# A change to a kernel

A Trainium2 kernel in raw Bass. Each change is traced through the code before it is run; then its result is given, and at the end why.

## The inputs

From the reference program:

~~~python
D_MODEL = 1024
BATCH = 1
SEQ = 256
DEPTH = 2
GRID_W = 64
CTX_LEN = 256
EPS = 1e-6
MIX_WIDTH = D_MODEL
FOURIER_WIDTH = MIX_WIDTH // 4
N_FOURIER_HEADS = 4
FOURIER_HEAD_DIM = FOURIER_WIDTH // N_FOURIER_HEADS
POOL_WIDTH = MIX_WIDTH // 4
POOL_WINDOWS = (2, 4, 8, 16)
POOL_GROUP_DIM = POOL_WIDTH // len(POOL_WINDOWS)
ATTN_WIDTH = MIX_WIDTH // 2
HEAD_DIM = 128
N_Q_HEADS = ATTN_WIDTH // HEAD_DIM
N_KV_HEADS = 2
Q_PER_KV = N_Q_HEADS // N_KV_HEADS
KV_WIDTH = N_KV_HEADS * HEAD_DIM
ROPE_HALF = HEAD_DIM // 2
ROPE_THETA = 10000.0
Q_BLOCK = 128
F_OFF = 0
P_OFF = F_OFF + FOURIER_WIDTH
Q_OFF = P_OFF + POOL_WIDTH
K_OFF = Q_OFF + ATTN_WIDTH
V_OFF = K_OFF + KV_WIDTH
IN_WIDTH = V_OFF + KV_WIDTH
N_EXPERTS = 16
EC_CAPACITY_FACTOR = 2
EXPERT_FF = D_MODEL
CHUNK = 64
D_RWKV = D_MODEL // 2
RWKV_HEAD = 64
RWKV_HEADS = D_RWKV // RWKV_HEAD
LORA_W = 64
LORA_A = 64
LORA_V = 32
LORA_G = 160
RWKV_GN_EPS = 64e-5
D_MLSTM = D_MODEL // 2
MLSTM_HEADS = 4
CONV_W = 4
def setup_inputs(seed=0):
    out = dict(first_inputs(seed))
    for name, value in second_inputs(seed + 1).items():
        if name != "x":
            out[name + "_2"] = value
    return out
def setup_inputs(seed=0):
    import zlib
    import numpy as np
    out = dict(_drawn_inputs(seed))
    spreads = {}
    factors = {'norm1_g': 6.621,
     'norm2_g': 4.078,
     'q_norm_g': 8.0,
     'k_norm_g': 8.0,
     'rw_w_up_2': 3.898,
     'rw_a0_2': 3.094,
     'rw_k_k_2': 197.382,
     'rw_gn_w_2': 58.832,
     'rw_gn_b_2': 129.879,
     'vres_bias_2': 200.0,
     'ml_conv_b_2': 8.0,
     'ml_i_bias_2': 200.0,
     'ml_norm_w_2': 52.93,
     'ffn1_norm_2': 8.0,
     'rw_k_a_2': 3.926,
     'rw_r_k_2': 4.021,
     'vres_down_2': 8.0,
     'vres_up_2': 8.0,
     'ffn2_norm_2': 8.0}
    for name, (base, spread) in spreads.items():
        noise = np.random.default_rng([zlib.crc32(name.encode()), seed]).standard_normal(out[name].shape)
        drawn = base * np.exp(spread * noise) if base else spread * noise
        out[name] = __import__('jax').numpy.asarray(drawn.astype(out[name].dtype))
    for name, factor in factors.items():
        out[name] = (out[name] * factor).astype(out[name].dtype)
    return out
~~~

## The kernel

This version passes the check below. Parts that the changes do not touch are left out, as marked.

~~~python
from contextlib import ExitStack
import numpy as np
import concourse.bass as bass
from concourse import mybir
F32 = mybir.dt.float32
ALU = mybir.AluOpType
ACT = mybir.ActivationFunctionType
AX = mybir.AxisListType
P = 128
D = 1024
KC = D // P
SEQ = 256
TT = SEQ // P
DEPTH = 2
NE = 16
# ... lines 16 to 23 left out
SPARE, MIXED, ONCE, ROOMY = 6, 7, 8, 9
# ... lines 25 to 29 left out
D_FF = 2816
FC = D_FF // P
# ... lines 32 to 37 left out
    def at(self, n):
        return self.base + n
# ... lines 40 to 51 left out
class Core:
# ... lines 53 to 60 left out
        self.used = sig("weights_used")
# ... lines 62 to 73 left out
        self.scaled = sig("gained_chunk_ready")
        self.squared = sig("chunk_squared")
        self.summed = sig("squares_summed")
        self.mean = sig("mean_square_ready")
        self.turned = sig("mean_square_inverted")
        self.rooted = sig("inverse_rms_ready")
        self.linear = sig("gate_scaled")
        self.first = sig("conditioning_landed")
# ... lines 82 to 103 left out
        self.weighed = sig("head_weights_ready")
        self.headed = sig("head_products")
# ... lines 106 to 111 left out
        self.hturned = sig("heads_turned")
# ... lines 113 to 142 left out
        self.mixed = sig("fourier_pool_products")
        self.mixread = sig("fourier_pool_products_read")
        self.formed = sig("pair_products_formed")
# ... lines 146 to 150 left out
        self.mingled = sig("weight_differences_ready")
        self.smade = sig("token_sums_ready")
        self.copied = sig("partial_products_copied")
        self.joined = sig("products_joined")
        self.hread = sig("turned_hidden_read")
# ... lines 156 to 160 left out
    def end(self):
        for s in self.signals:
            s.base = s.count
    def mark(self, ins, s):
        ins.then_inc(s.h, 1)
        s.count += 1
# ... lines 167 to 176 left out
        for used in range(len(self.tiles) + 1):
# ... lines 178 to 190 left out
    def slot(self, n):
        return self.places[self.home[n]]
    def issue(self, sp, n):
        width, s = self.tiles[n]
        first = width // 2 if n in self.split else width
        sp.dma_start(self.slot(n)[:, 0:first], s[:, 0:first]).then_inc(self.landed[self.home[n]].h, 16)
        if first < width:
            sp.dma_start(self.slot(n)[:, first:width], s[:, first:width]).then_inc(self.rest.h, 16)
# ... lines 199 to 207 left out
    def arrived(self, pe, n):
        pe.wait_ge(self.landed[self.home[n]].h, 16 * self.turn[n])
def bc(ap, axis, n):
    a = ap.unsqueeze(axis)
    shape = list(a.shape)
    shape[axis] = n
    return a.broadcast_to(shape)
class Arrays:
    pass
class Norm:
    def __init__(self, K, X, H, sq, gain, source, eps=EPS):
        self.K, self.X, self.H, self.sq, self.gain, self.source, self.eps = K, X, H, sq, gain, source, eps
        self.fresh, self.given = 0, 0
        self.sum, self.var, self.r = K.tmp[:, 0:SEQ], K.tmp[:, SEQ:2 * SEQ], K.tmp[:, 2 * SEQ:3 * SEQ]
    def refresh(self, v, c):
        K, x = self.K, self.X[:, c, :]
# ... lines 224 to 231 left out
    def scaled_at(self, c):
        return self.K.scaled.at(c + 1 - self.given)
    def gained(self, v, c):
        K = self.K
# ... lines 236 to 242 left out
    def vector_gained(self, v):
        K = self.K
        for c in range(2):
            K.mark(v.tensor_scalar(self.H[:, c, :], self.X[:, c, :], self.gain[:, c:c + 1], None, ALU.mult), K.scaled)
        v.wait_ge(K.scaled.h, K.scaled.count)
# ... lines 248 to 261 left out
        K = self.K
# ... lines 263 to 265 left out
    def vector_sum(self, v, st, here=True):
        K, sq = self.K, self.sq
# ... lines 268 to 272 left out
    def tensor_mean(self, pe, bank):
        K = self.K
        pe.wait_ge(K.summed.h, K.summed.at(1))
        K.mark(pe.matmul(K.PS[:, bank, 0:SEQ], K.ones, self.sum, start=True, stop=True), K.mean)
    def vector_turn(self, v, st, bank):
        K = self.K
        v.wait_ge(K.mean.h, K.mean.at(1))
        st(v.tensor_scalar(self.var, K.PS[:, bank, 0:SEQ], 1.0 / D, self.eps, ALU.mult, ALU.add))
        K.mark(v.reciprocal(self.r, self.var), K.turned)
    def scalar_root(self, a_):
        K = self.K
        a_.wait_ge(K.turned.h, K.turned.at(1))
        K.mark(a_.activation(self.r, self.r, ACT.Sqrt), K.rooted)
    def ready(self, eng):
        eng.wait_ge(self.K.rooted.h, self.K.rooted.at(1))
def ada_product(K, pe, sil, n, bank):
    w = K.slot(n).rearrange("p (k f) -> p k f", k=KC)
    for k in range(KC):
        for j in range(4):
            m = pe.matmul(K.PS[32 * j:32 * j + 32, bank, 0:P], sil[:, k, :], w[:, k, j * P:(j + 1) * P], start=k == 0, stop=k == KC - 1,
                          skip_group_check=True, tile_position=(0, 32 * j))
# ... lines 294 to 298 left out
def heads_project_stage(K, R, H, n, ada, bias, gain, ga, sil, cT, squares, rows, groups, loads, zero, x, sizes, gains, sq, turned, stat, first):
    nc, n0, tiles = K.nc, K.eaten, len(groups)
# ... lines 301 to 311 left out
    with nc.Block() as block:
# ... lines 313 to 335 left out
        def rotate(pe, h0, count):
            for j in range(count):
                pe.wait_ge(K.scaled.h, K.scaled.at(h0 + j + 1))
# ... lines 339 to 342 left out
        def _(pe):
# ... lines 344 to 354 left out
            def sums_turned():
                pe.wait_ge(K.sumread.h, K.sumread.at(1))
                for t in range(4):
                    m = pe.matmul(K.PS[:, TOKEN, t:t + 1], K.tmp[:, t * P:(t + 1) * P], K.ones[:, 0:1], start=t == 0, stop=t == 3,
                                  skip_group_check=True)
# ... lines 360 to 407 left out
            for t in range(1, tiles):
                K.arrived(pe, n1 + t)
                w = K.slot(n1 + t).rearrange("p (k f) -> p k f", k=KC)
                for job in groups[t]:
# ... lines 412 to 415 left out
                    elif job[0] == "p":
                        pe.wait_ge(K.dve.h, K.dve.at(jobs.index(("a", job[1])) + 1))
# ... lines 418 to 434 left out
                    if c == 13:
                        pe.wait_ge(K.rooted.h, K.rooted.at(1))
# ... lines 437 to 444 left out
        def _(a_):
            def row(place):
                K.mark(a_.activation(rows[:, place * P:(place + 1) * P], K.PS[:, ADA + place % 2, 0:P], ACT.Copy), K.rowread)
            if first:
                a_.wait_ge(K.first.h, K.first.count)
# ... lines 450 to 454 left out
            def root():
# ... lines 456 to 480 left out
            a_.wait_ge(K.turned.h, K.turned.at(1))
            K.mark(a_.activation(stat[:, 0:nc_], stat[:, 32:32 + nc_], ACT.Sqrt), K.rooted)
        @block.vector
        def _(v):
            st = Steps(v, K.dve_order)
            def rotary(h0, count):
                v.wait_ge(K.scaled.h, K.scaled.at(h0 + count))
# ... lines 488 to 497 left out
            v.wait_ge(K.summed.h, K.summed.at(1))
            K.mark(v.tensor_copy(K.tmp[:, 0:512], K.PS[:, SCALE, :]), K.sumread)
            v.wait_ge(K.summed.h, K.summed.at(2))
# ... lines 501 to 516 left out
            for c, job in enumerate(jobs):
# ... lines 518 to 527 left out
                if c == 9:
                    v.wait_ge(K.mean.h, K.mean.at(1))
# ... lines 530 to 545 left out
def attention_stage(K, q, k, v_, jobs, prob, probT, stat, rms, mix, sil, rows, NA, sums, fp, pt, W, scr, streams):
    nc, n0 = K.nc, K.eaten
# ... lines 548 to 554 left out
    def scale(i):
        h, qt, k0, kt = jobs[i]
        at = h * (q.shape[2] // P) + qt
# ... lines 558 to 564 left out
    with nc.Block() as block:
        @block.tensor
        def _(pe):
# ... lines 568 to 573 left out
            def piece(j):
# ... lines 575 to 577 left out
                if j < 2:
                    pe.wait_ge(K.turned.h, K.turned.at(1))
# ... lines 580 to 647 left out
        def _(v):
            def piece_read(j):
                s, step, bank = j // 8, j % 8, K.PS[:, 6 + j % 2, :]
                here = slice(s * SEQ, (s + 1) * SEQ)
                v.wait_ge(K.mixed.h, K.mixed.at(j + 1))
# ... lines 653 to 670 left out
            for i in range(n):
# ... lines 672 to 682 left out
                if i == NA:
                    v.wait_ge(K.mean.h, K.mean.at(1))
# ... lines 685 to 690 left out
            v.wait_ge(K.turned.h, K.turned.at(1))
            v.wait_ge(K.mixread.h, K.mixread.at(8 * streams))
        @block.scalar
        def _(a_):
# ... lines 695 to 701 left out
            def normalized(i):
                kt = jobs[i][3]
                a_.wait_ge(K.dve.h, inverted(i))
                K.mark(a_.activation(prob[:, i % 2, 0:kt * P], prob[:, i % 2, 0:kt * P], ACT.Copy,
                                     scale=stat[:, i, 3:4]), K.act2)
# ... lines 707 to 719 left out
def gather(pe, M, S, g, piece, bank):
    s, half = piece // 2, piece % 2
    for c in range(4):
        for t in range(TT):
            m = pe.matmul(bank[:, c * P:(c + 1) * P], M.Htm[:, s * TT + t, (4 * half + c) * P:(4 * half + c + 1) * P],
                          M.selr[g % 2][:, (t * S + s) * P:(t * S + s + 1) * P], start=c + t == 0, stop=c == 3 and t == TT - 1,
                          skip_group_check=True)
    return m
def expert_columns(M, g, piece, bank):
    s, half = piece // 2, piece % 2
# ... lines 730 to 744 left out
def mix_route_stage(K, mix, R, streams, ada, norm2, bias, sil, rows, wr, wr2, M):
    nc, n0, S = K.nc, K.eaten, streams
    n, nt = S * SEQ, S * TT
    shift, scale, gate2 = ada[:, 24:32, :], ada[:, 32:40, :], ada[:, 40:48, :]
# ... lines 749 to 752 left out
    low = K.tmp[0:2, 112:112 + NE]
# ... lines 754 to 760 left out
    def index(t):
        return (t % TT) * S + t // TT
    with nc.Block() as block:
# ... lines 764 to 767 left out
        def _(pe):
            def side(c):
                if c == 0:
                    K.all_loaded(pe)
                    pe.wait_ge(K.scaled.h, K.scaled.at(S))
                pe.wait_ge(K.fresh.h, K.fresh.at(S * (c + 1)))
                if c >= 2:
                    pe.wait_ge(K.act2.h, K.act2.at(c - 1))
                for t in range(nt):
                    m = pe.transpose(K.PS[:, 4 + c % 2, t * P:(t + 1) * P], R[:, c, t * P:(t + 1) * P], K.ident)
                K.mark(m, K.turned)
                if c % together == together - 1:
                    for d in range(c - together + 1, c + 1):
                        for s in range(S):
                            g = 32 * (S * (d % together) + s)
                            m = pe.matmul(LG[g:g + 32, 0:SEQ], wr2[:, s, d, :], R[:, d, s * SEQ:(s + 1) * SEQ], start=d < together,
                                          stop=d >= KC - together, skip_group_check=True, tile_position=(0, g))
                    if c == KC - 1:
                        K.mark(m, K.scored)
            for c in range(KC):
# ... lines 788 to 796 left out
                if c == 0:
                    for k in range(KC):
                        m = pe.matmul(PR[0:2, 400:400 + NE], shift[:, k, :], wr[:, k, :], start=k == 0, stop=k == KC - 1,
                                      skip_group_check=True)
# ... lines 801 to 819 left out
            for i in range(TT):
                m = pe.matmul(PR[0:S * NE, i * P:(i + 1) * P], aff[:, i * S * NE:(i + 1) * S * NE], K.ident, start=i == 0, stop=i == TT - 1,
                              skip_group_check=True)
# ... lines 823 to 836 left out
        def _(a_):
            st = Steps(a_, K.act_order)
            for c in range(KC):
                a_.wait_ge(K.turned.h, K.turned.at(c + 1))
# ... lines 841 to 865 left out
        def _(v):
# ... lines 867 to 881 left out
            for c in range(KC):
# ... lines 883 to 890 left out
                if c == 0:
                    v.wait_ge(K.mean.h, K.mean.at(1))
# ... lines 893 to 899 left out
            v.wait_ge(K.first.h, K.first.at(1))
# ... lines 901 to 908 left out
            v.wait_ge(K.first.h, K.first.at(2))
# ... lines 910 to 912 left out
            v.wait_ge(K.mean.h, K.mean.at(2))
# ... lines 914 to 921 left out
            v.wait_ge(K.mean.h, K.mean.at(3))
# ... lines 923 to 933 left out
def moe_stage(K, M, R, ga, shift, gate, streams, layer, loads, squares):
    n0, S = K.eaten, streams
    hs, hT = M.hs, M.hT
    TURNED, GIVEN = 2, 6
    def first(e):
# ... lines 939 to 954 left out
    with K.nc.Block() as block:
# ... lines 956 to 963 left out
        def _(pe):
# ... lines 965 to 982 left out
            def down_up(e):
# ... lines 984 to 987 left out
                for k in range(KC):
# ... lines 989 to 991 left out
                    if k == 6 and n + 1 in K.split:
                        pe.wait_ge(K.rest.h, 16 * (layer + 1))
# ... lines 994 to 1052 left out
        def _(a_):
# ... lines 1054 to 1057 left out
            def act_hidden(e):
                for hf in range(2):
                    a_.wait_ge(K.used.h, first(e) + 2 + hf + 1)
# ... lines 1061 to 1085 left out
        def _(v):
# ... lines 1087 to 1102 left out
            for e in range(NE + 1):
# ... lines 1104 to 1107 left out
                for g, bank in turns(e):
                    v.wait_ge(K.rooted.h, K.rooted.at(g + 1))
# ... lines 1110 to 1132 left out
    at, out = 0, {}
# ... lines 1134 to 1142 left out
def block1(K, T, second_block, layers=DEPTH):
    nc, A = K.nc, K.work
    R = K.R.rearrange("p (k t) -> p k t", k=KC)
    H = K.H.rearrange("p (k t) -> p k t", k=KC)
# ... lines 1147 to 1149 left out
    K.ga2 = ga2
    for layer in range(layers):
# ... lines 1152 to 1154 left out
        vec = K.vec[:, layer * N_VEC1:(layer + 1) * N_VEC1]
# ... lines 1156 to 1204 left out
        M.Y = [K.H[:, 2048 * b:2048 * b + 2048].rearrange("p (s f) -> p s f", s=2) for b in range(2)]
        M.aff, M.codes, M.r = K.small[:, 256:320], K.small[:, 320:384], K.tmp[:, 36:40]
        mix_route_stage(K, mix, R, streams, ada, vc("norm2"), vc("ada_b"), sil, A[:, 10752:10752 + 2 * P].rearrange("p (i f) -> p i f", i=2), wr,
                        scr[:, 0:512].rearrange("p (s k e) -> p s k e", s=2, k=KC), M)
        moe_stage(K, M, R, ga2, ada[:, 24:32, :], ada[:, 40:48, :], streams, layer, second_block if last else [], None if last else squares)
VEC2, N_VEC2 = columns([("ffn1", KC), ("mix", KC), ("mu", 15), ("w0", 4), ("a0", 4), ("k_k", 4), ("k_a", 4), ("r_k", 4), ("gn_w", 4),
                        ("gn_b", 4), ("vres_b", 4), ("conv_w", 32), ("conv_b", 8), ("ml_norm", 4), ("ffn2", KC), ("gates_b", 1),
                        ("final", KC)])
NH = 8
NM = 4
NCH = SEQ // CH
GN_EPS = 64e-5
ML_EPS = 1e-5
EXP_M_HALF = float(np.exp(-0.5))
# ... lines 1219 to 1230 stand in the diff
        w = K.slot(n).rearrange("p (k h f) -> p k h f", k=KC, h=2)
        return w[:, 0:4, 0, :], w[:, 0:4, 1, :], w[:, 4:KC, 0, :], w[:, 4:KC, 1, :]
    def rows(u):
        w = K.slot(n1 + u)[:, 0:2 * D].rearrange("p (c f) -> p c f", c=2)
        return w[:, 0, 0:512], w[:, 0, 512:1024], w[:, 1, 0:512], w[:, 1, 512:1024]
# ... lines 1236 to 1256 stand in the diff
            K.load(sp, loads)
# ... lines 1258 to 1316 stand in the diff
                b11, b12, b21, b22 = rows(u)
                T, n = B.TO[:, u % 3], n1 + u
                if i == M1:
                    K.arrived(pe, n)
                    if u == 5:
                        pe.wait_ge(K.shared.h, K.shared.at(8))
                    a, b = hid[:, 2 * u, t0], b11
                elif i == M2:
                    a, b = hid[:, 2 * u + 1, t0], b21
                elif i == M6:
                    pe.wait_ge(K.mingled.h, weighed(n, 4))
                    if u == 0:
                        pe.wait_ge(K.shared.h, K.shared.at(4))
                    a, b = sums(u, 1), T[:, 1, :]
                elif i == M7:
                    if u == 0:
                        pe.wait_ge(K.joined.h, joined(STEPS - 1, 3))
                    a, b = sums(u, 2), T[:, 0, :]
                elif i == M4:
# ... lines 1336 to 1342 stand in the diff
                return pe.matmul(K.PS[:, BANK[i], :], a, b, start=u == 0, stop=u == STEPS - 1, skip_group_check=True)
            def turn_out(i, bank):
                pe.wait_ge(K.banked.h, K.banked.at(i))
# ... lines 1346 to 1353 stand in the diff
                    m = add(u, i)
                K.mark(m, K.used)
                if u == 0:
                    turn(STEPS - 1)
            for i in (M1, M2, M6, M7, M4, M5, M3):
                for u in range(LATE, STEPS):
                    m = add(u, i)
# ... lines 1361 to 1367 stand in the diff
            m.then_inc(K.used.h, 3)
            K.used.count += 3
            turn_out(3, 3)
            turn_out(4, 2)
        @block.scalar
        def _(a_):
            def copy(j, out, src, product):
# ... lines 1375 to 1414 stand in the diff
            def difference(out, a, b):
                K.mark(v.tensor_tensor(out, a, b, ALU.subtract), K.mingled)
            def settle():
                v.wait_ge(K.mingled.h, K.mingled.count)
            def mingle_begin(n, parts, T):
                b11, b12, b21, b22 = parts
                K.arrived(v, n)
                difference(T[:, 0], b22, b12)
                difference(b12, b12, b11)
            def mingle_end(n, parts, T):
                b11, b12, b21, b22 = parts
                settle()
                difference(T[:, 1], b22, b12)
                settle()
# ... lines 1429 to 1435 stand in the diff
            def mingle_out(u):
                parts = rows(u), B.TO[:, u % 3]
                if u > 2:
                    v.wait_ge(K.used.h, n1 + u - 2)
                mingle_begin(n1 + u, *parts)
                mingle_end(n1 + u, *parts)
            def share(part, a, b):
                pair = hid[:, 2 * a:2 * b, :].rearrange("p (u c) t -> p u c t", c=2)
                a11, a12, a21, a22 = pair[:, :, 0, t0], pair[:, :, 1, t0], pair[:, :, 0, t1], pair[:, :, 1, t1]
                out = B.shares[part]
                K.mark(v.tensor_tensor(out[:, 0], a21, a22, ALU.add), K.shared)
                K.mark(v.tensor_tensor(out[:, 2], a11, a21, ALU.subtract), K.shared)
                v.wait_ge(K.shared.h, K.shared.at(4 * part + 1))
                K.mark(v.tensor_tensor(out[:, 1], out[:, 0], a11, ALU.subtract), K.shared)
                v.wait_ge(K.shared.h, K.shared.at(4 * part + 3))
                K.mark(v.tensor_tensor(out[:, 3], a12, out[:, 1], ALU.subtract), K.shared)
# ... lines 1452 to 1526 stand in the diff
            st(v.tensor_tensor(q, m1, K.PS[:, BANK[M6], :], ALU.add))
            v.wait_ge(K.summed_out.h, K.summed_out.at(4))
            st(v.tensor_tensor(u3, q, K.PS[:, BANK[M7], :], ALU.add))
            v.wait_ge(K.summed_out.h, K.summed_out.at(5))
            combine(c21, u3, K.PS[:, BANK[M4], :], K.banked)
            v.wait_ge(K.summed_out.h, K.summed_out.at(6))
            st(v.tensor_tensor(q, q, K.PS[:, BANK[M5], :], ALU.add))
            combine(c22, u3, K.PS[:, BANK[M5], :], K.banked)
            v.wait_ge(K.turned_out.h, K.turned_out.at(2))
            following.vector_early(v)
            v.wait_ge(K.used.h, n1 + STEPS)
# ... lines 1538 to 1543 left out
    K.eaten += 2 * STEPS
# ... lines 1545 to 1548 left out
def mixer_stage(K, N, Z, QK, loads, A, vc, causal, VF, layer):
    nc, n0, H = K.nc, K.eaten, N.H
    last = len(MIX_ORDER) - 1
    FIRST = (4, 5, 6, 7)
    MEAN = 0
# ... lines 1554 to 1570 left out
    with nc.Block() as block:
# ... lines 1572 to 1576 left out
        def _(pe):
            def scores(h):
                if h >= 1:
                    pe.wait_ge(K.weighed.h, K.weighed.at(h))
# ... lines 1581 to 1587 left out
            def head_out(h):
                pe.wait_ge(K.weighed.h, K.weighed.at(h + 1))
# ... lines 1590 to 1598 left out
            for k in range(KC):
                pe.wait_ge(K.scaled.h, N.scaled_at(k))
# ... lines 1601 to 1683 left out
        def _(a_):
            def delay(j):
                c = moved[j]
                a_.wait_ge(K.read.h, K.read.at(MIX_ORDER.index(c) + 1))
# ... lines 1688 to 1692 left out
            def begin(c):
                a_.wait_ge(K.read.h, K.read.at(MIX_ORDER.index(15 + c) + 1))
# ... lines 1695 to 1728 left out
            a_.wait_ge(K.read.h, K.read.at(MIX_ORDER.index(30) + 1))
# ... lines 1730 to 1756 left out
        def _(v):
# ... lines 1758 to 1773 left out
            def decays(h):
                v.wait_ge(K.scored.h, K.scored.at(h + 1))
                if h >= 2:
                    v.wait_ge(K.headed.h, K.headed.at(h - 1))
# ... lines 1778 to 1784 left out
            def keep(h):
                v.wait_ge(K.headed.h, K.headed.at(h + 1))
# ... lines 1787 to 1798 left out
            den, mean, var = A.den, A.mean, A.var.rearrange("p (i h) -> p i h", h=NM)
            s3 = A.sq.rearrange("p (i h d) -> p i h d", i=TT, h=NM)
            raw = A.hv[:, :, :, HD]
            for p, chunk in enumerate(MIX_ORDER):
# ... lines 1803 to 1876 left out
                if p == 31:
                    v.wait_ge(K.hturned.h, K.hturned.at(1))
# ... lines 1879 to 1929 left out
def out_stage(K, mix, N):
    nc, n0, R = K.nc, K.eaten, N.X
    with nc.Block() as block:
# ... lines 1933 to 1946 left out
        def _(v):
# ... lines 1948 to 1954 left out
            v.wait_ge(K.scaled.h, K.scaled.at(KC))
# ... lines 1956 to 1961 left out
def final_stage(K, N, out):
    PIECES = 2
    per = KC // PIECES
    with K.nc.Block() as block:
        @block.vector
        def _(v):
# ... lines 1968 to 1971 left out
            v.wait_ge(K.fresh.h, N.fresh_at(KC - 1))
# ... lines 1973 to 1987 left out
        def _(sp):
            for i in range(PIECES):
                sp.wait_ge(K.dve.h, K.dve.at(per * (i + 1)))
                sp.dma_start(out[:, i * per:(i + 1) * per, :], N.H[:, i * per:(i + 1) * per, :]).then_inc(K.stored.h, 16)
# ... lines 1992 to 2010 left out
def rwkv_inverse_stage(K, E, Q, R, Kt, Bt, V, LT, MT, RK, RB, Vt, Ktt, Btt, Qtt, X, XT, Pr, off, levels, eye, MV, U, XQ):
# ... lines 2012 to 2015 left out
    with K.nc.Block() as block:
        @block.tensor
        def _(pe):
# ... lines 2019 to 2028 left out
            def product(bank, a, b, g):
                for i in range(TT):
                    for p in range(4):
                        for c in (2 * i, 2 * i + 1):
                            o, u = slice((c % 2) * CH, (c % 2) * CH + CH), unit(c, 2 * p + g)
                            m = pe.matmul(K.PS[o, bank + g, (u % NH) * CH:(u % NH + 1) * CH], a[o, u, :], b[o, u, :],
                                          start=u % NH == 0, stop=c >= 2 and p == 3, skip_group_check=True)
                return m
# ... lines 2037 to 2093 left out
        def _(v):
            st = Steps(v, K.dve_order)
            def masked(n, pair, out, mask):
                v.wait_ge(K.formed.h, K.formed.at(n + 1))
# ... lines 2098 to 2154 left out
def recurrence_stage(K, XQ, R, RK, RB, Vt, Ktt, Btt, U, SA, S, Y, wend, sq, gn_w, gn_b, BON, G, YA, YB, H, r, gates, late, out):
    nc, n0 = K.nc, K.eaten
# ... lines 2157 to 2160 left out
    early = [c for c in range(KC) if c not in late]
    def half(h):
# ... lines 2163 to 2165 left out
    with nc.Block() as block:
# ... lines 2167 to 2170 left out
        def _(pe):
# ... lines 2172 to 2182 left out
            def gate(j):
# ... lines 2184 to 2189 left out
            def ahead(i):
                for h in range(NH):
                    f, hs = half(h), slice(h * CH, (h + 1) * CH)
                    for c in (2 * i, 2 * i + 1):
                        pe.matmul(K.PS[half(c), 5, hs], RK[half(c), unit(c, h), :], Vt[half(c), i, hs], start=h == 0, stop=False,
                                  skip_group_check=True)
# ... lines 2196 to 2241 left out
            for j in range(KC):
                if j < 2:
                    pe.wait_ge(K.lateread.h, K.lateread.at(j + 1))
                if j >= 4:
                    pe.wait_ge(K.weighed.h, K.weighed.at(j - 3))
# ... lines 2247 to 2263 left out
        def _(v):
# ... lines 2265 to 2316 left out
            mean, var = K.small[:, 128:144], K.small[:, 144:160]
# ... lines 2318 to 2331 left out
            v.wait_ge(K.hturned.h, K.hturned.at(1))
# ... lines 2333 to 2342 left out
            for j in range(KC):
                if j < KC - 1:
                    v.wait_ge(K.headed.h, K.headed.at(j + 1))
# ... lines 2346 to 2348 left out
                v.wait_ge(K.weighed.h, K.weighed.at(j + 1))
# ... lines 2350 to 2353 left out
def block2(K, T, layers=DEPTH):
    nc, m = K.nc, K.main
    chunks = "p (c t) -> p c t"
    X = m[:, 4096:6144].rearrange(chunks, c=KC)
    H = m[:, 0:2048].rearrange(chunks, c=KC)
# ... lines 2359 to 2362 left out
    def c4(a):
        return a.rearrange(chunks, c=4)
# ... lines 2365 to 2369 left out
    vec = K.vec
    def vc(name):
        at, w = VEC2[name]
        return vec[:, at:at + w]
    K.strict, K.incl, K.heads64 = K.const("strict", CONST2), K.const("incl", CONST2), K.const("heads64", CONST2)
    K.ident, K.ones = K.const("ident", CONST2), K.const("ones", CONST2)
    causal = K.const("causal", CONST2).rearrange("p (i t) -> p i t", i=TT)
    H2 = m[:, 2048:4096].rearrange(chunks, c=KC)
# ... lines 2378 to 2387 stand in the diff
        B.T = m[:, 6144:12288].rearrange("p (b i k f) -> p b i k f", b=2, i=3, k=4)
        B.shares = [m[:, 9216:9216 + 2560].rearrange(halves, i=4, u=5), m[:, 6144:9216].rearrange(halves, i=4, u=6)]
        B.TO = m[:, 12288:16896].rearrange("p (b i f) -> p b i f", b=3, i=3)
# ... lines 2391 to 2402 stand in the diff
        a.wa, a.gu, a.gu2, a.G = aux[:, 0:512], aux[:, 512:1024], aux[:, 1024:1536], c4(aux[:, 1536:2560])
        a.vd, a.vu = aux[:, 2560:2816].rearrange("p (k f) -> p k f", k=KC), aux[:, 2816:3328]
        a.low, a.M = aux[:, 3328:3584], aux[:, 3584:3840]
        a.rows = m[:, F0 + 1032:F0 + 3080]
        a.VT = m[:, F0:F0 + 1032].rearrange("p (i h d) -> p i h d", i=TT, h=NM)
        a.hv = m[:, F0 + 1032:F0 + 2064].rearrange("p (i h d) -> p i h d", i=TT, h=NM)
        a.D = m[:, F0 + 2064:F0 + 3088].rearrange("p (b i t) -> p b i t", b=2, i=TT)
# ... lines 2410 to 2415 left out
        a.mean = K.small[:, 128:136].rearrange("p (i h) -> p i h", h=NM)
# ... lines 2417 to 2422 left out
        if layer > 0:
            loads += [(a.vd, T["vres_down"][layer - 1].rearrange("(k p) f -> p k f", p=P)), (a.vu[0:32, :], T["vres_up"][layer - 1])]
        mixer_stage(K, mixed, Z, QK, loads, a, vc, causal, VF, layer)
# ... lines 2426 to 2434 left out
        S = Z[:, 12, :].rearrange("p (a v) -> p a v", a=4)
        recurrence_stage(K, c4(z2), c4(z0), mat(z5), mat(f2), tok(e0), tok(e1), tok(s2), tok(z1), tok(z4), S, tok(d0), wend, z3,
                         vc("gn_w"), vc("gn_b"), c4(f1), a.G, c4(z0), Z[:, 15:19, :], H, mixed.r, Z[:, 31:47, :],
                         [4 * MIX_LATE + j - 31 for j in range(4)], H)
        second = norm("ffn2", None, H2)
# ... lines 2440 to 2446 stand in the diff
    L = DEPTH
    w, mu = I["w_in_2"], I["shift_mu_2"]
    z = np.zeros((L, D, 1), w.dtype)
    def cols(a, parts):
        out = []
        for p in parts:
# ... lines 2453 to 2455 left out
    first = [(0, 1536), (1536, 1664), (1664, 1792), (1792, 1824)]
    T["mix_in"] = col_tiles(cols(w, first + [(ml, ml + 4), 28, (ml + 4, ml + 8), 60, (rw, ml), (ml + 8, ml + 8 + 2048), P]))
    mu = fm(cols(mu, first + [96]))
# ... lines 2459 to 2470 left out
        T[n] = c(I[n + "_2"])
    T["br_a"], T["br_b"] = col_tiles(I["br_a_2"], D)[:, 0], col_tiles(I["br_b_2"], D)[:, 0]
    T["mix_out"] = col_tiles(I["w_out_2"])
def build_tiles(K, T, layers1=DEPTH, layers2=DEPTH):
    for layer in range(layers1):
# ... lines 2476 to 2485 left out
    for layer in range(layers2):
# ... lines 2487 to 2493 left out
WORK = 16896
# ... lines 2495 to 2497 left out
def program(nc, *args, layers1=DEPTH, layers2=DEPTH):
    T = dict(zip(INS, args[:-1]))
    out = args[-1]
    with ExitStack() as ctx:
        K = Core(nc, ctx)
# ... lines 2503 to 2505 left out
        main = sb("main", 4096 + 4096 + WORK)
        K.R = main[:, 0:4096]
        K.H = main[:, 4096:8192]
        K.work = main[:, 8192:8192 + WORK]
        K.HW = main[:, 4096:4096 + 8192]
        K.main = main[:, :]
# ... lines 2512 to 2514 left out
        K.vec = sb("vectors", max(DEPTH * N_VEC1, N_VEC2))[:, :]
        K.small = sb("small", 384)[:, :]
        K.tmp = sb("tmp", 1024)[:, :]
        K.sil = sb("conditioning", 256)[:, :]
        K.aux = shared[:, N_CONST2:N_CONST2 + 3840]
        K.places = [ring[:, TILE * s:TILE * (s + 1)] for s in range(SLOTS)] + [shared[:, spare:spare + TILE], K.work[:, MIX:MIX + TILE], K.H, K.work[:, ROOM:ROOM + TILE]]
        K.PS = ctx.enter_context(nc.psum_tensor("banks", [P, 8, 512], F32))[:, :, :]
# ... lines 2522 to 2524 left out
        K.ident, K.ones, K.rotT, K.dft_d = (const(n) for n in ("ident", "ones", "rotT", "dft_d"))
        K.cos, K.sin, K.iota = const("cos"), const("sin"), const("iota")
        K.const = const
        build_tiles(K, T, layers1, layers2)
        block = layers1 * TILES1
        def allowed(n):
            more = [SPARE] if n < block else []
# ... lines 2532 to 2535 left out
        K.out = out
# ... lines 2537 to 2552 left out
    for half in (0, 64):
# ... lines 2554 to 2607 left out
    T = {}
# ... lines 2609 to 2616 left out
        T[name] = col_tiles(I[name])
# ... lines 2618 to 2637 left out
~~~

## The check

Each version is built for the chip and then run in the instruction-level simulator with its race detector on. The run must end, and the outputs must be finite and agree with the reference within bounds. A version can fail by a data race, a semaphore race, a deadlock, NaN or inf, wrong values, a read of memory that it has not written, or a refusal by the build. The simulator fills memory that was never written with NaN and refuses most reads of bytes that still belong to an earlier tile.

## Change 1, to the kernel above

~~~diff
--- before.py
+++ after.py
@@ -1219,12 +1219,14 @@
 def ffn_stage(K, N, B, headed, following, gains, loads=()):
     nc, n0, STEPS, H = K.nc, K.eaten, FC // 2, N.H
     n1 = n0 + STEPS
-    MEAN, TURNED, SIDE, OTHER = 6, 0, 2, 7
-    MEAN_AT = 2 if headed else 4
+    MEAN, TURNED, OTHER = 6, 0, 7
     M1, M7, M6, M2, M5, M4, M3 = range(7)
+    early = (M1, M2, M7, M6, M5, M4)
+    usual = (M1, M7, M6, M2, M5, M4)
     BANK = {M1: 4, M2: 5, M6: 6, M7: 7, M4: 1, M5: 3, M3: 2}
     LATE = STEPS - 3
-    Hn, S, hid, low, ends = B.Hn, B.S, B.hid, B.low, B.ends
+    S, hid, low, ends = B.S, B.hid, B.low, B.ends
+    root, mean = K.tmp[:, 2 * SEQ:2 * SEQ + 2], K.tmp[:, 2 * SEQ + 2:2 * SEQ + 4]
     t0, t1 = slice(0, P), slice(P, 2 * P)
     m1s, m7s, qs, q5s = (B.mid[:, i, :] for i in range(4))
     def blocks(n):
@@ -1236,21 +1238,21 @@
     def sums(u, i):
         return B.shares[0][:, i, u, :] if u < 5 else B.shares[1][:, i, u - 5, :]
     def main(j):
-        return K.PS[:, 1 if j % 2 else 3, 0:SEQ]
+        return K.PS[:, 3 if j % 2 else 1, 0:SEQ]
     def other(j):
         return K.PS[:, OTHER, 0:SEQ]
     def side(j):
-        return K.PS[:, SIDE, 0:SEQ]
+        return K.PS[:, 2 if j else 4, 0:SEQ]
     def formed(j, product):
-        return K.formed.at(6 * (j - 1) + product + 1)
+        return K.formed.at(6 * j + (usual if j else early).index(product) + 1)
     def joined(j, i):
-        return K.joined.at(3 * (j - 1) + i)
+        return K.joined.at(3 * j + i)
     def copied(j, i):
-        return K.copied.at(4 * (j - 1) + i)
+        return K.copied.at(4 * j + i)
     def hidden(j, i):
-        return K.dve.at(2 + 2 * (j - 1) + i)
+        return K.dve.at(3 * j + i)
     def weighed(n, i):
-        return K.mingled.at(4 * (n - n0 - 1) + i)
+        return K.mingled.at(4 * (n - n0) + i)
     with nc.Block() as block:
         @block.sync
         def _(sp):
@@ -1258,59 +1260,57 @@
             K.refill(sp, n0, 2 * STEPS)
         @block.tensor
         def _(pe):
-            def first_hidden():
-                K.arrived(pe, n0)
-                w = K.slot(n0).rearrange("p (k h g f) -> p k h g f", k=KC, h=2, g=2)
-                for k in range(KC):
-                    if not headed:
-                        pe.wait_ge(K.scaled.h, N.scaled_at(k))
-                    for c in range(2):
-                        for g in range(2):
-                            m = pe.matmul(K.PS[:, 4 + c, g * SEQ:(g + 1) * SEQ], w[:, k, c, g, :], H[:, k, :],
-                                          start=g + k == 0, stop=g == 1 and k == KC - 1, skip_group_check=True)
-                        if k == KC - 1:
-                            K.mark(m, K.used if c == 1 else K.pe)
-                    if k == MEAN_AT:
-                        N.tensor_mean(pe, MEAN)
-            def product(out, a, t, b, begin, end):
+            def product(out, a, t, b, begin, end, chunk=None):
                 for k in range(4):
+                    if chunk is not None:
+                        pe.wait_ge(K.scaled.h, N.scaled_at(chunk + k))
                     m = pe.matmul(out, a[:, k, t], b[:, k, :], start=begin and k == 0, stop=end and k == 3, skip_group_check=True)
                 return m
             def turn(j):
-                pe.wait_ge(K.dve.h, hidden(j, 2))
-                if j > 1:
-                    pe.wait_ge(K.hread.h, K.hread.at(j - 1))
+                pe.wait_ge(K.dve.h, hidden(j, 3))
+                if j > 0:
+                    pe.wait_ge(K.hread.h, K.hread.at(j))
                 for place, i in enumerate((0, 2, 3, 1)):
                     m = pe.transpose(K.PS[:, TURNED, place * P:(place + 1) * P], low[:, j % 2, i, :], K.ident)
                 K.mark(m, K.hturned)
+            def mean_columns():
+                pe.wait_ge(K.summed.h, K.summed.at(1))
+                for i in range(2):
+                    m = pe.matmul(K.PS[:, MEAN, i:i + 1], N.sum[:, i * P:(i + 1) * P], K.ones[:, 0:1], start=i == 0, stop=i == 1,
+                                  skip_group_check=True)
+                K.mark(m, K.mean)
             def step(j):
                 n = n0 + j
                 b11, b12, b21, b22 = blocks(n)
                 T = B.T[:, j % 2]
+                chunk = 0 if j == 0 and not headed else None
                 K.arrived(pe, n)
-                if j == 1:
-                    pe.wait_ge(K.smade.h, K.smade.at(2))
-                if j > 2:
-                    pe.wait_ge(K.dve.h, hidden(j - 2, 2))
-                K.mark(product(main(j), Hn[:, 0:4], t0, b11, True, False), K.formed)
-                pe.wait_ge(K.mingled.h, weighed(n, 1))
-                if j == 1:
-                    pe.wait_ge(K.smade.h, K.smade.at(3))
+                if j > 1:
+                    pe.wait_ge(K.dve.h, hidden(j - 2, 3))
+                K.mark(product(main(j), H[:, 0:4], t0, b11, True, False, chunk), K.formed)
+                if j == 0:
+                    K.mark(product(side(j), H[:, 4:KC], t0, b21, True, True, None if chunk is None else 4), K.formed)
+                    pe.wait_ge(K.smade.h, K.smade.at(1))
                 else:
                     pe.wait_ge(K.joined.h, joined(j - 1, 3))
+                pe.wait_ge(K.mingled.h, weighed(n, 1))
                 K.mark(product(other(j), S[:, 2], t0, T[:, 0], True, False), K.formed)
-                if j > 1:
+                if j > 0:
                     turn(j - 1)
+                else:
+                    pe.wait_ge(K.smade.h, K.smade.at(3))
                 pe.wait_ge(K.mingled.h, weighed(n, 3))
-                if j == 1:
-                    pe.wait_ge(K.smade.h, K.smade.at(6))
                 pe.wait_ge(K.copied.h, copied(j, 1))
                 K.mark(product(main(j), S[:, 1], t0, T[:, 1], False, False), K.formed)
-                K.mark(product(side(j), Hn[:, 4:KC], t0, b21, True, True), K.formed)
+                if j > 0:
+                    K.mark(product(side(j), H[:, 4:KC], t0, b21, True, True), K.formed)
                 pe.wait_ge(K.copied.h, copied(j, 3))
                 K.mark(product(main(j), S[:, 0], t0, b12, False, False), K.formed)
                 pe.wait_ge(K.mingled.h, weighed(n, 4))
-                K.mark(product(other(j), Hn[:, 4:KC], t1, T[:, 2], False, True), K.formed)
+                K.mark(product(other(j), H[:, 4:KC], t1, T[:, 2], False, True), K.formed)
+                if j == 0:
+                    mean_columns()
+                    pe.wait_ge(K.smade.h, K.smade.at(4))
                 pe.wait_ge(K.copied.h, copied(j, 4))
                 K.mark(product(main(j), S[:, 3], t0, b22, False, True), K.used)
             def add(u, i):
@@ -1336,7 +1336,7 @@
                     a, b = hid[:, 2 * u + 1, t1], T[:, 2, :]
                 elif i == M5:
                     if u == 0:
-                        pe.wait_ge(K.dve.h, hidden(STEPS - 1, 2))
+                        pe.wait_ge(K.dve.h, hidden(STEPS - 1, 3))
                     a, b = sums(u, 0), b12
                 else:
                     a, b = sums(u, 3), b22
@@ -1346,8 +1346,7 @@
                 for c in range(4):
                     m = pe.transpose(K.PS[:, bank, c * P:(c + 1) * P], ends[:, 2 + i, c * P:(c + 1) * P], K.ident)
                 K.mark(m, K.turned_out)
-            first_hidden()
-            for j in range(1, STEPS):
+            for j in range(STEPS):
                 step(j)
             for u in range(LATE):
                 for i in (M1, M2, M6, M7, M4, M5, M3):
@@ -1361,7 +1360,7 @@
                 if i != M3:
                     K.mark(m, K.summed_out)
                 if i == M7:
-                    pe.wait_ge(K.hread.h, K.hread.at(STEPS - 1))
+                    pe.wait_ge(K.hread.h, K.hread.at(STEPS))
                     turn_out(1, 0)
                 if i == M5:
                     turn_out(2, 1)
@@ -1375,40 +1374,41 @@
                 a_.wait_ge(K.formed.h, formed(j, product))
                 K.mark(a_.activation(out, src, ACT.Copy), K.copied)
             def read_turned(j):
-                a_.wait_ge(K.hturned.h, K.hturned.at(j))
+                a_.wait_ge(K.hturned.h, K.hturned.at(j + 1))
                 K.mark(a_.activation(hid[:, 2 * j:2 * j + 2, :], K.PS[:, TURNED, :].rearrange("p (c t) -> p c t", c=2), ACT.Copy), K.hread)
             if not headed:
                 N.scalar_head(a_)
-            N.scalar_root(a_)
-            for j in range(1, STEPS):
-                if j > 1:
+            for j in range(STEPS):
+                if j > 0:
                     a_.wait_ge(K.joined.h, joined(j - 1, 2))
                 copy(j, m1s, main(j), M1)
                 copy(j, m7s, other(j), M7)
-                if j > 1:
+                if j > 0:
                     a_.wait_ge(K.joined.h, joined(j - 1, 3))
                 copy(j, qs, main(j), M6)
-                if j > 1:
+                if j > 0:
                     read_turned(j - 1)
                 copy(j, q5s, main(j), M5)
-                if j == 1:
-                    for c in range(2):
-                        a_.wait_ge(K.linear.h, K.linear.at(2 * c + 1))
-                        K.mark(a_.activation(B.sg0[:, c, :], B.sg0[:, c, :], ACT.Silu), K.act)
+                if j == 0:
+                    a_.wait_ge(K.turned.h, K.turned.at(1))
+                    K.mark(a_.activation(root, mean, ACT.Sqrt), K.rooted)
                 a_.wait_ge(K.joined.h, joined(j, 3))
-                if j > 1:
-                    a_.wait_ge(K.dve.h, hidden(j - 1, 1))
-                K.mark(a_.activation(B.sg[:, 0:3, :], B.cs[:, :, t0], ACT.Silu), K.act)
+                if j > 0:
+                    a_.wait_ge(K.dve.h, hidden(j - 1, 2))
+                else:
+                    a_.wait_ge(K.rooted.h, K.rooted.at(1))
+                K.mark(a_.activation(B.sg[:, 0, :], B.cs[:, 0, t0], ACT.Silu, scale=root[:, 0:1]), K.act)
+                K.mark(a_.activation(B.sg[:, 1:3, :], B.cs[:, 1:3, t0], ACT.Silu, scale=root[:, 1:2]), K.act)
                 a_.wait_ge(K.used.h, n0 + j + 1)
-                if j > 1:
-                    a_.wait_ge(K.dve.h, hidden(j - 1, 2))
-                K.mark(a_.activation(B.sg[:, 3, :], main(j)[:, t0], ACT.Silu), K.act)
+                if j > 0:
+                    a_.wait_ge(K.dve.h, hidden(j - 1, 3))
+                K.mark(a_.activation(B.sg[:, 3, :], main(j)[:, t0], ACT.Silu, scale=root[:, 0:1]), K.act)
             read_turned(STEPS - 1)
             a_.wait_ge(K.summed_out.h, K.summed_out.at(1))
             K.mark(a_.activation(ends[:, 0, :], K.PS[:, BANK[M1], :], ACT.Copy), K.copied)
             if loads:
                 K.all_loaded(a_)
-            a_.wait_ge(K.copied.h, K.copied.at(4 * (STEPS - 1) + 1))
+            a_.wait_ge(K.copied.h, K.copied.at(4 * STEPS + 1))
         @block.vector
         def _(v):
             st = Steps(v, K.dve_order)
@@ -1429,7 +1429,7 @@
                 difference(T[:, 2], b21, T[:, 1])
             def mingle(j):
                 parts = blocks(n0 + j), B.T[:, j % 2]
-                if j > 2:
+                if j > 1:
                     v.wait_ge(K.used.h, n0 + j - 1)
                 mingle_begin(n0 + j, *parts)
                 mingle_end(n0 + j, *parts)
@@ -1452,75 +1452,66 @@
             def join(j):
                 v.wait_ge(K.formed.h, formed(j, M2))
                 v.wait_ge(K.copied.h, copied(j, 1))
-                if j > 1:
-                    v.wait_ge(K.dve.h, hidden(j - 1, 1))
+                if j > 0:
+                    v.wait_ge(K.dve.h, hidden(j - 1, 2))
                 K.mark(v.tensor_tensor(B.cs[:, 0, :], m1s, side(j), ALU.add), K.joined)
+            def scaled(i, out, up, gate, half):
+                K.mark(v.scalar_tensor_tensor(out=out, in0=up, scalar=root[:, half:half + 1], in1=gate, op0=ALU.mult, op1=ALU.mult), K.dve)
             def finish(j):
                 v.wait_ge(K.copied.h, copied(j, 4))
                 K.mark(v.tensor_tensor(B.cs[:, 1, :], q5s, m7s, ALU.add), K.joined)
                 v.wait_ge(K.formed.h, formed(j, M4))
                 K.mark(v.tensor_tensor(B.cs[:, 2, :], qs, other(j), ALU.add), K.joined)
-                v.wait_ge(K.act.h, K.act.at(2 + 2 * (j - 1) + 1))
-                if j > 2:
-                    v.wait_ge(K.hturned.h, K.hturned.at(j - 2))
+                v.wait_ge(K.act.h, K.act.at(3 * j + 1))
+                if j > 1:
+                    v.wait_ge(K.hturned.h, K.hturned.at(j - 1))
                 v.wait_ge(K.joined.h, joined(j, 3))
-                K.mark(v.tensor_tensor(low[:, j % 2, 0:3, :], B.cs[:, :, t1], B.sg[:, 0:3, :], ALU.mult), K.dve)
-                v.wait_ge(K.act.h, K.act.at(2 + 2 * (j - 1) + 2))
+                scaled(j, low[:, j % 2, 0, :], B.cs[:, 0, t1], B.sg[:, 0, :], 0)
+                v.wait_ge(K.act.h, K.act.at(3 * j + 2))
+                scaled(j, low[:, j % 2, 1:3, :], B.cs[:, 1:3, t1], B.sg[:, 1:3, :], 1)
+                v.wait_ge(K.act.h, K.act.at(3 * j + 3))
                 v.wait_ge(K.used.h, n0 + j + 1)
-                K.mark(v.tensor_tensor(low[:, j % 2, 3, :], main(j)[:, t1], B.sg[:, 3, :], ALU.mult), K.dve)
-            def gate_begin():
-                for c in range(2):
-                    if c == 0:
-                        v.wait_ge(K.pe.h, K.pe.at(1))
-                    else:
-                        v.wait_ge(K.used.h, n0 + 1)
-                    K.mark(v.tensor_tensor(B.sg0[:, c, :], K.PS[:, 4 + c, 0:SEQ], N.r, ALU.mult), K.linear)
-                    K.mark(v.tensor_tensor(B.up0[:, c, :], K.PS[:, 4 + c, SEQ:2 * SEQ], N.r, ALU.mult), K.linear)
-            def gate_end():
-                for c in range(2):
-                    v.wait_ge(K.act.h, K.act.at(c + 1))
-                    v.wait_ge(K.linear.h, K.linear.at(2 * c + 2))
-                    K.mark(v.tensor_tensor(hid[:, c, :], B.up0[:, c, :], B.sg0[:, c, :], ALU.mult), K.dve)
+                scaled(j, low[:, j % 2, 3, :], main(j)[:, t1], B.sg[:, 3, :], 0)
             def combine(out, a, b, signal):
                 K.mark(v.tensor_tensor(out, a, b, ALU.add), signal)
+            parts, T = blocks(n0), B.T[:, 0]
+            b11, b12, b21, b22 = parts
             if not headed:
                 N.vector_head(v)
+                v.wait_ge(K.scaled.h, N.scaled_at(KC - 1))
+            K.mark(v.tensor_tensor(S[:, 2], H[:, 0:4, t0], H[:, 0:4, t1], ALU.subtract), K.smade)
+            K.arrived(v, n0)
+            difference(T[:, 0], b22, b12)
+            K.mark(v.tensor_tensor(S[:, 0], H[:, 0:4, t1], H[:, 4:KC, t1], ALU.add), K.smade)
+            difference(b12, b12, b11)
+            v.wait_ge(K.smade.h, K.smade.at(2))
+            K.mark(v.tensor_tensor(S[:, 1], S[:, 0], H[:, 0:4, t0], ALU.subtract), K.smade)
+            mingle_end(n0, parts, T)
+            v.wait_ge(K.smade.h, K.smade.at(3))
+            K.mark(v.tensor_tensor(S[:, 3], H[:, 4:KC, t0], S[:, 1], ALU.subtract), K.smade)
             N.vector_sum(v, st, here=not headed)
-            first = blocks(n0 + 1), B.T[:, 1]
-            mingle_begin(n0 + 1, *first)
-            N.vector_turn(v, st, MEAN)
-            N.ready(v)
-            for b in range(2):
-                K.mark(v.tensor_tensor(Hn[:, 4 * b:4 * b + 4, :], H[:, 4 * b:4 * b + 4, :], bc(N.r, 1, 4), ALU.mult), K.smade)
-            v.wait_ge(K.smade.h, K.smade.at(2))
-            K.mark(v.tensor_tensor(S[:, 2], Hn[:, 0:4, t0], Hn[:, 0:4, t1], ALU.subtract), K.smade)
-            K.mark(v.tensor_tensor(S[:, 0], Hn[:, 0:4, t1], Hn[:, 4:KC, t1], ALU.add), K.smade)
-            v.wait_ge(K.smade.h, K.smade.at(4))
-            K.mark(v.tensor_tensor(S[:, 1], S[:, 0], Hn[:, 0:4, t0], ALU.subtract), K.smade)
-            v.wait_ge(K.smade.h, K.smade.at(5))
-            K.mark(v.tensor_tensor(S[:, 3], Hn[:, 4:KC, t0], S[:, 1], ALU.subtract), K.smade)
-            mingle_end(n0 + 1, *first)
-            gate_begin()
-            for j in range(1, STEPS):
-                if j > 1 and j + 1 < STEPS:
+            for j in range(STEPS):
+                if 0 < j and j + 1 < STEPS:
                     mingle(j + 1)
                 if j == STEPS - 1:
                     mingle_out(0)
                     v.wait_ge(K.used.h, n0 + STEPS - 1)
                     share(0, 0, 5)
                 join(j)
-                if j == 1:
-                    mingle(2)
-                    gate_end()
+                if j == 0:
+                    mingle(1)
+                    v.wait_ge(K.mean.h, K.mean.at(1))
+                    st(v.tensor_scalar(mean, K.PS[:, MEAN, 0:2], 1.0 / D, N.eps, ALU.mult, ALU.add))
+                    K.mark(v.reciprocal(mean, mean), K.turned)
                 finish(j)
             mingle_out(1)
             v.wait_ge(K.used.h, n0 + STEPS)
-            v.wait_ge(K.hread.h, K.hread.at(STEPS - 1))
+            v.wait_ge(K.hread.h, K.hread.at(STEPS))
             share(1, 5, STEPS)
             for u in range(2, STEPS):
                 mingle_out(u)
             m1, q, u3, c11, c21, c22, c12 = (ends[:, i, :] for i in range(7))
-            v.wait_ge(K.copied.h, K.copied.at(4 * (STEPS - 1) + 1))
+            v.wait_ge(K.copied.h, K.copied.at(4 * STEPS + 1))
             v.wait_ge(K.summed_out.h, K.summed_out.at(2))
             combine(c11, m1, K.PS[:, BANK[M2], :], K.banked)
             v.wait_ge(K.summed_out.h, K.summed_out.at(3))
@@ -2378,10 +2369,9 @@
     sq = Z[:, 40:48, :]
     def norm(name, source, h=H):
         return Norm(K, X, h, sq, vc(name), source)
-    def buffers(Hn):
+    def buffers():
         B, aux = Arrays(), K.aux
         halves = "p (i u t) -> p i u t"
-        B.Hn = Hn.rearrange(chunks, c=KC)
         B.S = aux[:, 0:2048].rearrange("p (i k t) -> p i k t", i=4, k=4)
         B.mid, B.cs = aux[:, 2048:3072].rearrange(chunks, c=4), aux[:, 3072:3840].rearrange(chunks, c=3)
         B.ends = aux[:, 0:3584].rearrange(chunks, c=7)
@@ -2391,12 +2381,11 @@
         B.sg = m[:, 16896:17408].rearrange(chunks, c=4)
         B.low = m[:, 17408:18432].rearrange("p (b i f) -> p b i f", b=2, i=4)
         B.hid = m[:, F0:F0 + FC * SEQ].rearrange(chunks, c=FC)
-        B.sg0, B.up0 = B.hid[:, FC - 4:FC - 2, :], B.hid[:, FC - 2:FC, :]
         return B
     ahead = norm("ffn1", K.R.rearrange("p (k t) -> p k t", k=KC)[:, :, 0:SEQ])
     for layer in range(layers):
         mixed = norm("mix", "products")
-        ffn_stage(K, ahead, buffers(m[:, 2048:4096]), False, mixed, True)
+        ffn_stage(K, ahead, buffers(), False, mixed, True)
         QK = m[:, 2048:4096].rearrange(chunks, c=8)
         aux = K.aux
         a = Arrays()
@@ -2440,7 +2429,7 @@
         out_stage(K, H, second)
         more = layer + 1 < layers
         ahead = norm("ffn1" if more else "final", "products")
-        ffn_stage(K, second, buffers(m[:, 0:2048]), True, ahead, more, [(vec[:, 0:N_VEC2], T["vec2"][layer + 1])] if more else [])
+        ffn_stage(K, second, buffers(), True, ahead, more, [(vec[:, 0:N_VEC2], T["vec2"][layer + 1])] if more else [])
     final_stage(K, ahead, K.out)
 def host_layout2(np, I, T, fm, col_tiles, ffn_tiles, row_tiles):
     c = np.ascontiguousarray
~~~

### Trace

1. The diff, in order.
- Constants: `SIDE` goes; `MEAN` stays bank 6 and `TURNED` bank 0. `early` and `usual` give product orders. `Hn` goes; `root` and `mean` are `K.tmp[:, 512:514]` and `[514:516]`.
- Helpers: `main(j)` is bank 1 for even j and 3 for odd; `side(j)` is bank 4 at j=0, else 2. Counts move to 6j, 3j, 4j, 3j and 4(n-n0).
- Tensor queue: `first_hidden` goes; `step(0)` runs on unnormalised `H`; `mean_columns` writes two columns of bank 6.
- Scalar queue: `scalar_root` goes; Sqrt goes to `root`; Silu takes `scale=root[...]`; three `act` marks per step.
- Vector queue: sums made from `H`; `scaled` multiplies by `root`; `gate_begin/end`, `vector_turn` and `Hn` go.
- block2: `buffers()` without `Hn`, `sg0`, `up0`.

2. Algebra of the normalisation. Row t of the hidden product is scaled by r[t]. `mean_columns` uses `N.sum[:, i*P:(i+1)*P]` as stationary against a ones column, giving [128 tokens, 1] per half. `low` is therefore tokens on partitions, since the stationary operand is `H[..., t]`. cs0 = m1 + side is c11 (token half 0). The Winograd form has M4 completing the lower-left block and M5 the lower-right; cs1 and cs2 must be second-half rows, and `main` after M3 the first half, c12. The turn order (0, 2, 3, 1) places c11 then place 1 = index 2, place 2 = index 3, place 3 = index 1. `hid` is [c, t], c=0: places 0 and 1, c=1: places 2 and 3. So index 0 = c11, index 2 = c21, index 3 = c12, index 1 = c22. Scale column 0 for indices 0 and 3, column 1 for 1 and 2. This agrees with the code.

3. Check of the product chain. main: M1 = A11·B11. other: M7 = S2(A11−A21)·T0(B22−B12). main += M6 = S1·T1, giving q. side = A12·B21. main += M5 = S0·b12 (B12−B11). other += M4 = A12-block t1, T2. cs1 = q5s+m7s = M1+M6+M5+M7 = c22. cs2 = qs + (M7+M4) = c21. main final = M1+M6+M5+M3 = c12. Correct, and M7 alone is copied before M4 accumulates.

4. Does j=0 count correctly? `formed` marks at j=0: M1, side(M2), M7, M6, M5, M4, matching `early`. For j>0: M1, M7, M6, M2, M5, M4, matching `usual`. Six each. `copied` gets four: M1, M7, M6, M5. `joined` three, `dve` three, `act` three. `dve` is also marked by `K.dve_order`? `st = Steps(v, K.dve_order)` uses another signal, so `N.vector_sum` and the mean's `st` do not disturb `K.dve`. `final copied` is 4·11+1 = 45 against 44 copies then one from M1 end: agrees.

5. `smade` order on Vector: 1 = S2, 2 = S0, 3 = S1, 4 = S3. Tensor: M7 waits 1, M6 waits 3, M5 reads S0 (2, passed), M3 waits 4. S1 waits 2; S3 waits 3. All agree.

6. `mingled`: base at block start. For j=0: T0 (1), b12 (2), then `mingle_end` settles, T1 (3), settle, T2 (4). `weighed(n0, i)` = at(i). j=1: mingle(1) inside the j=0 iteration gives 5..8, `weighed(n0+1,1)` = at(5). j=1 iteration mingles 2. At j=10, mingle_out(0) follows, `weighed(n,4)` with n = n1 = n0+11: at(44+4). Tiles 0..10 give 44, so it agrees. b12 is overwritten while M1 reads b11: disjoint. Does b12's overwrite collide with a T0 read of b12? `difference(T[:,0], b22, b12)` reads b12, then a Vector write of b12, as the previous code, which passes, did for every tile it mingled.

7. Buffer reuse of `B.T`: mingle(2) writes T[0] after `used` ≥ n0+1, step 0's end. mingle(1) writes T[1] with no wait, first use. `B.T` lies at m[6144:12288]. In layer 0, X is 4096:6144, clear. T[:,0] is 6144:9216, written at block start now, where formerly T[:,1] (9216:12288) was written early and T[:,0] only by mingle(2), after step 0. Are bytes 6144:9216 still being used by an earlier stage? Blocks end between stages, and the previous stage's Vector work precedes. `sq` is Z[:, 40:48, :]: Z's base is omitted. Is `sq` inside the new region? For Z at 6144, chunk 40 starts at 6144+10240 = 16384, to 18432; this overlaps `B.TO` end and `B.sg`, `B.low`.

8. Follow that overlap: B.sg at 16896:17408 and low at 17408:18432. `vector_sum` reads `sq`; `sg` is first written after `rooted`, which needs `turned`, `mean`, `summed`, hence after the sums. Closed for the Vector reads; low is written by Vector later. The scalar head writes `sq`, before anything on its own queue.

9. Does `N.sum` = tmp[0:256] collide? `root` and `mean` are at 512:516, in the place of `N.r`. The following norm's `vector_early` may write tmp, with `root` last read by finish(10) and Silu, whose completions are waited on. `vector_sum` may use tmp partials, `var` 256:512; not `r` as far as printed. `mean` written by `st` and then read by `reciprocal` on the same engine: `st` is a Steps object that evidently marks and waits, as in `vector_turn`, where `self.var` is read by `reciprocal` at once. Closed alike by that chain. `headed` case: the sum partials come from out_stage, and `here=False`.

10. Does Tensor deadlock at j=0? Tensor: M1, M2, M7 (smade 1, mingled 1), M6 (smade 3, mingled 3, copied 1), M5 (copied 3), M4 (mingled 4), mean_columns (summed 1), M3 (smade 4, copied 4). Vector: S and mingle, sum, join(0) (formed M2, copied 1), mingle(1), mean wait, reciprocal, finish(0). Scalar: four copies, waits `turned`, Sqrt, waits joined 3, `rooted`, Silu. finish: copied 4, formed M4, marks joined 3, waits act 1. No cycle. Tile n0+1 arrival is independent of step 0, as slots exceed one.

11. PSUM hazards. At j=0 bank 4 holds side(0), read by join(0). Bank 4 is next written by adds after step 10. Bank 6 holds the mean, read by Vector at j=0. Bank 2 at j=1 is Tensor's first write to it in the stage. Bank 7: M7 of step 1 waits joined(0,3). Bank 1 at j=2 waits hidden(0,3), Vector's read; Scalar's read of main(0) precedes act 3, on which it depends. Bank 3 at j=1: does anything still read it? New block. M2 at j≥1 writes bank 2 after copied(j,1), which follows joined(j-1,2), which follows joined(j-1,1): read finished. In the `headed` case the previous stage's banks ended with its block.

12. Does the mean's start flag clear live bits? Bank 6 has no other group. Bank 6's two columns: start at i=0, stop at i=1; the second finds bits clear and overwrites. Fine.

13. Scalar `cs` reads: Silu at j reads cs; Vector's join(j+1) overwrites cs0 after hidden(j,2), which needs act 1 and 2. `sg[0:3]` at j waits hidden(j-1,2), `sg[3]` waits hidden(j-1,3). cs1 rewrite in finish(j+1) follows join(j+1)'s wait for hidden(j,2). `low[:, j%2]` reused at j=2 waits hturned 1 = turn(0). `turn(j)` waits hread.at(j): turn(1) needs hread 1. hread at j=10 is STEPS=11 total, matched by read_turned(10). hturned waited j+1: correct.

14. `hid` write by read_turned(0) at F0: F0 is omitted; it formerly held chunks 0 and 1 too. In layer 1, could hid[0:2] alias live data? Formerly Vector wrote it in gate_end in the same phase. `Hn` space no longer matters. `share(0,0,5)` at j=10 needs hid chunks 0..9, i.e. read_turned up to 4; `used` n0+10 means step 9, whose turn(8) waits hread 8. Closed. It writes m[9216:11776], T[:,1]; used≥n0+10 covers step 9. T[:,0] is used by step 10; untouched. share(1) writes 6144:9216 after used n0+11. `B.S` versus `ends`: ends[0] is aux 0:512, S0, written after summed_out, after step 10.

15. `scaled` waits: chunk 0 product waits scaled_at(0..3) and side waits 4..7, so H is ready; Vector waits scaled_at(7). If `headed`, H came from an earlier block; `given` chunks of `vector_gained` in `scaled_at` are ordered. S reads H chunks that Vector wrote; `vector_gained` waits. In the in-order count, scaled_at(7) = at(8−given) covers all; Tensor formerly relied on each k separately.

16. Operand legality: `scalar_tensor_tensor` with in0 from PSUM, in1 in SBUF, scalar [P,1] SBUF: one PSUM input. In `low[:, j%2, 1:3, :]`, shapes [128,2,128] all match. Fp32 throughout.

17. Magnitudes: unnormalised H is only scaled up, r multiplies afterwards; fp32 error remains relative. In Winograd terms tokens of different rms mix across t0 and t1 (S2 subtracts across them), which could lose a little, not much, with similar rms.

18. Weighing. The riskiest new access is the early write of `B.T[:, 0]` and the late `sg` over `sq`; the chain summed→mean→turned→rooted closes the second, the block boundary the first. The forecast is a pass.

Verdict before the run: it passes the check (chance of passing: 80 in 100).

### Result

The version failed with a data race.

~~~text
PsumBankConflict: PSUM bank conflict (core 0): Activation READ(banks) and the earlier PE WRITE(banks) both use PSUM bank 1, partitions 0-31, and nothing orders them: the earlier instruction is PE instruction #4086 and engine Activation is only synchronized with PE instructions through #4081.
Prior Instruction I-7719 :  PE Matmult out=[dt.float32@banks_set+512:[[4096, 128], [1, 512]]] in=[dt.float32@main_set+13312:[[25088, 128], [1, 512]], dt.float32@main_set+18816:[[25088, 128], [1, 128]]] start_tensor_calc=True stop_tensor_calc=False tile_size=(128, 128) tile_position=(0, 0) 
Current Instruction I-8064 : ACT Activation wait:S[vector_ready]>=214 out=[dt.float32@main_set+17280:[[25088, 128], [1, 128]]] in=[dt.float32@banks_set+512:[[4096, 128], [1, 128]], 0, dt.float32@tmp_set+512:[[1024, 128], [1, 1]], 0] func=ActivationFunctionType.Silu  update:S[scalar_ready]++1
~~~

## Trying a fix

The matmul, with `start` set, puts 512 columns in bank 1 from moving operand main+13312, which is `T[:, 2, :]` of `B.TO[:, 0]` (12288 + 1024). That is `add(0, M4)`, since `BANK[M4]` is 1. The Activation writes main+17280, `B.sg[:, 3, :]`, from `main(j)` in bank 1 with scale tmp+512, `root[:, 0:1]`. With `STEPS` 11 the last step is 10; the changed `main` puts even steps in bank 1. The adds run M4 before M5, and only M5 waits for `hidden(STEPS - 1, 3)`. Vector's read in `scaled(j, low[:, j % 2, 3, :], ...)` is equally exposed. The last step's `main` bank must belong to the product behind that wait. Restoring the parity gives bank 3, `BANK[M5]`, and moves no wait.

~~~diff
--- before.py
+++ after.py
@@ -1239,5 +1239,5 @@
         return B.shares[0][:, i, u, :] if u < 5 else B.shares[1][:, i, u - 5, :]
     def main(j):
-        return K.PS[:, 3 if j % 2 else 1, 0:SEQ]
+        return K.PS[:, 1 if j % 2 else 3, 0:SEQ]
     def other(j):
         return K.PS[:, OTHER, 0:SEQ]
~~~

Step 10 now uses bank 3, and M5 waits for its last Vector read, which follows the Scalar read. Bank 1 was last used by step 9, whose reads `turn(9)` awaited before M4. At step 0, bank 3 is free and differs from `side(0)` in bank 4. No count changes. Remaining risks are a later fault that the first one hid, in the headed stage or the next norm, and rounding from unnormalised token sums; neither outweighs the closed order. Chance of passing: 88 in 100.

The patched version failed with a data race.

~~~text
PsumBankConflict: PSUM bank conflict (core 0): PE WRITE(banks) and the earlier DVE READ(banks) both use PSUM bank 3, partitions 0-31, and nothing orders them: the earlier instruction is DVE instruction #1280 and engine PE is only synchronized with DVE instructions through #1278. Two engines may not access one 2048-byte PSUM bank within the same 32-partition quadrant at the same time, reads included and whether or not their bytes overlap (here partitions 0-127 on DVE and 0-127 on PE): the bank is one single-ported RAM per partition and the hardware does not arbitrate. On trn2 the NEFF runs to completion and NRT reports TRAINIUM_NC_ERROR_TYPE_PSUM_COLLISION (NRT_EXEC_COMPLETED_WITH_ERR, code 1004), a colliding read can return corrupted data and a colliding Activation or DVE write is mostly dropped; measured for every pairing of a PE write, an Activation read or write and a DVE read or write in one block, clean across quadrants and across banks. Order the two with a semaphore wait, or put them on different banks. (neuron-cc's scheduler fences such pairs, in a pass concourse does not run
~~~

### A second try, on top of the first

The first collision is not reported again; its cause stands, but the patch fell short and brought another. The message is cut before its instruction lines: a PE write to bank 3 is ordered only through DVE #1278, while #1280 reads that bank. Inside the stage these bank 3 reuses wait: steps from 2 on for `hidden(j - 2, 3)`, M5 for `hidden(STEPS - 1, 3)`, `turn_out(3, 3)` for `banked`. `step(0)` alone has no wait on `K.dve`. The restored parity moved its `main` to bank 3, so it likely meets a DVE read of that bank that it does not wait for. A repair keeps even steps on bank 1 and makes `add(0, M4)` wait for the last hidden read. Swapping M4's and M5's banks instead would involve unprinted readers of the turned blocks.

~~~diff
--- before.py
+++ after.py
@@ -1239,5 +1239,5 @@
         return B.shares[0][:, i, u, :] if u < 5 else B.shares[1][:, i, u - 5, :]
     def main(j):
-        return K.PS[:, 1 if j % 2 else 3, 0:SEQ]
+        return K.PS[:, 3 if j % 2 else 1, 0:SEQ]
     def other(j):
         return K.PS[:, OTHER, 0:SEQ]
@@ -1334,4 +1334,6 @@
                     a, b = sums(u, 2), T[:, 0, :]
                 elif i == M4:
+                    if u == 0:
+                        pe.wait_ge(K.dve.h, hidden(STEPS - 1, 3))
                     a, b = hid[:, 2 * u + 1, t1], T[:, 2, :]
                 elif i == M5:
~~~

M4's wait follows Vector's last read of bank 1, itself behind Scalar's third `act` mark. Vector's `finish(10)` needs only PE work through step 10, so no cycle forms. Bank 3 held step 9, whose reads `turn(9)` awaited before M5. Step 0 is again on bank 1, which the first run passed at least once. The main risk is a similar uncovered read of banks 1, 4 or 7 at step 0 of a later stage. Chance of passing: 80 in 100.

The patched version passed the check.

The passing version differs from the first failing one only in M4's wait, so the run bears that wait out; nothing ran on a chip. The patch cures the fault. It gives up M4's overlap with step 10's last reads and makes M5's own wait redundant. "must belong" in the first try is false: a moved wait serves too. "bank 3 is free" was not shown, and it is false if the PE write in the second message is step 0's, as the waits inside the stage suggest. Which DVE read it met is in left-out lines.

## Why change 1 failed

The rule is in the messages: two engines may not use one PSUM bank in the same 32-partition quadrant unordered, reads included. Before the change the last step's `main` lay in bank 3, M5's bank, so M5's wait for the last hidden product protected it.

The second run points to the same rule at a stage's first write to a bank: it needs an order after the bank's last readers on other engines. Before the change, the first products went to banks 4 and 5, and bank 3 was not written before step 2.

A chip could be harmed (not run): M4 starts with `start=True` and can overwrite c12 before Scalar, and Vector's `scaled`, read it. The Trainium skill's PSUM page also gives wrong reads and an error for such a collision.

The trace in hindsight. Step 11 went wrong. It tested "Bank 1 at j=2 waits hidden(0,3)" and the first-trip banks, but never set the last trip, `main(10)`, against `BANK`. Step 1 had recorded the new bank of `main` for even and odd steps, but neither it nor a later step noted that this flips the old parity. The printed `add` would have shown it: M5 carries the wait on `K.dve`, the M4 branch carried none, and the loop order puts M4 before M5.

Step 11 also took "New block" and "the previous stage's banks ended with its block" as an order. That leaves out Vector's reads inside the block, and the second run's unordered Vector read of bank 3 comes from there. The patched version passes with step 0 on bank 1.

Step 12's "Bank 6 has no other group" is false for the whole block, since `BANK` gives M6 bank 6; that reuse is harmless, because Vector reads the mean at j=0, long before the adds.

Step 8 left part of step 7's overlap open: `B.TO` also covers 16384:16896 of the assumed `sq`. It closes because `mingle_out` starts only at j=10, after the sums. Step 9 inferred the wait inside `Steps` from `vector_turn`, which the printed lines do not show.

Step 18 named the wrong accesses as the riskiest.

To carry over. When a change alters which PSUM bank a loop's alternating buffer uses, work out the last trip's bank and match it with the next phase's bank table. Then find, for each first write there, the wait covering every reader of that last trip. Do the same for the first trip's bank and the readers before it, those of the same stage included.
